# A change to a kernel

A Trainium2 kernel in raw Bass. Each change is traced through the code before it is run; then its result is given, and at the end why.

## The inputs

From the reference program:

~~~python
D_MODEL = 1024
BATCH = 1
SEQ = 256
DEPTH = 2
GRID_W = 64
NA_HEADS = 8
NA_HEAD_DIM = 64
NA_WIDTH = NA_HEADS * NA_HEAD_DIM
NA_KR_MAX = 8
NA_KW = 16
HY_WIDTH = 512
HY_SHORT = 3
HY_POS_BANDS = 16
HY_POS_DIM = 1 + 2 * HY_POS_BANDS
HY_FFN_HIDDEN = 64
HY_DECAY_TARGET = 1e-2
HY_FAST_PCT = 0.3
HY_SLOW_PCT = 1.5
HY_FILTER_SCALE = 0.03
N_BRANCHES = 2
IN_WIDTH = 3 * NA_WIDTH + 3 * HY_WIDTH + N_BRANCHES * D_MODEL
PEER_HEADS = 8
PEER_NKEYS = 128
PEER_N = PEER_NKEYS * PEER_NKEYS
PEER_DKEY = 256
PEER_TOPK = 16
PEER_CHUNK = 128
EPS = 1e-6
kernel_name = "hybrid_na_hyena_peer_encoder"
_drawn_inputs = setup_inputs
def setup_inputs(seed: int = 0) -> dict:
    key = jax.random.key(seed)
    ks = iter(jax.random.split(key, 32))
    def nrm(shape, scale):
        return jax.random.normal(next(ks), shape, jnp.float32) * scale
    return {
        "x": nrm((BATCH, SEQ, D_MODEL), 1.0),
        "norm1_g": 1.0 + nrm((DEPTH, D_MODEL), 0.02),
        "w_in": nrm((DEPTH, D_MODEL, IN_WIDTH), D_MODEL ** -0.5),
        "gate_b": nrm((DEPTH, N_BRANCHES, D_MODEL), 0.02),
        "na_q_g": 1.0 + nrm((DEPTH, NA_HEAD_DIM), 0.02),
        "na_k_g": 1.0 + nrm((DEPTH, NA_HEAD_DIM), 0.02),
        "na_rpb": nrm((DEPTH, NA_HEADS, 2 * NA_KR_MAX - 1, 2 * NA_KW - 1), 0.02),
        "hy_conv_w": nrm((DEPTH, HY_SHORT, 3 * HY_WIDTH), HY_SHORT ** -0.5),
        "hy_conv_b": nrm((DEPTH, 3 * HY_WIDTH), 0.02),
        "hy_w1": nrm((DEPTH, HY_POS_DIM, HY_FFN_HIDDEN), HY_POS_DIM ** -0.5),
        "hy_b1": nrm((DEPTH, HY_FFN_HIDDEN), 0.02),
        "hy_freq": 1.0 + nrm((DEPTH, HY_FFN_HIDDEN), 0.02),
        "hy_w2": nrm((DEPTH, HY_FFN_HIDDEN, HY_FFN_HIDDEN), HY_FFN_HIDDEN ** -0.5),
        "hy_b2": nrm((DEPTH, HY_FFN_HIDDEN), 0.02),
        "hy_w3": nrm((DEPTH, HY_FFN_HIDDEN, 2 * HY_WIDTH), HY_FILTER_SCALE * HY_FFN_HIDDEN ** -0.5),
        "hy_bias": nrm((DEPTH, HY_WIDTH), 1.0),
        "w_up_na": nrm((DEPTH, NA_WIDTH, D_MODEL), NA_WIDTH ** -0.5),
        "w_up_hy": nrm((DEPTH, HY_WIDTH, D_MODEL), HY_WIDTH ** -0.5),
        "w_out": nrm((DEPTH, D_MODEL, D_MODEL), D_MODEL ** -0.5),
        "norm2_g": 1.0 + nrm((DEPTH, D_MODEL), 0.02),
        "peer_wq": nrm((DEPTH, D_MODEL, PEER_HEADS * PEER_DKEY), D_MODEL ** -0.5),
        "peer_subkeys": nrm((DEPTH, PEER_HEADS, 2, PEER_NKEYS, PEER_DKEY // 2), (PEER_DKEY // 2) ** -0.5),
        "peer_u": nrm((DEPTH, PEER_N, D_MODEL), D_MODEL ** -0.5),
        "peer_v": nrm((DEPTH, PEER_N, D_MODEL), D_MODEL ** -0.5),
    }
def setup_inputs(seed=0):
    import zlib
    import numpy as np
    out = dict(_drawn_inputs(seed))
    spreads = {}
    factors = {'gate_b': 8.0,
     'na_q_g': 8.0,
     'na_k_g': 8.0,
     'na_rpb': 8.0,
     'hy_b1': 8.0,
     'hy_freq': 8.0,
     'hy_b2': 8.0,
     'norm2_g': 8.0,
     'peer_wq': 2.918,
     'peer_subkeys': 2.918,
     'peer_u': 3.248,
     'peer_v': 2.905}
    for name, (base, spread) in spreads.items():
        noise = np.random.default_rng([zlib.crc32(name.encode()), seed]).standard_normal(out[name].shape)
        drawn = base * np.exp(spread * noise) if base else spread * noise
        out[name] = __import__('jax').numpy.asarray(drawn.astype(out[name].dtype))
    for name, factor in factors.items():
        out[name] = (out[name] * factor).astype(out[name].dtype)
    return out
~~~

## The kernel

This version passes the check below. Parts that the changes do not touch are left out, as marked.

~~~python
import math
from contextlib import ExitStack
import numpy as np
import concourse.bass as bass
from concourse import mybir
from concourse.alu_op_type import AluOpType as ALU
P = 128
D = 1024
S = 256
DEPTH = 2
GRID_W = 64
ROWS = S // GRID_W
NH = 8
HD = 64
KR_MAX = 8
KW = 16
HW = 512
BANDS = 16
POS = 1 + 2 * BANDS
FFN = 64
PH = 8
NK = 128
TOPK = 16
EPS = 1e-6
KT = D // P
TT = S // P
RING = 4
HT = D // 2
T_QK, T_V, T_HY, T_GATE = 0, 8, 12, 24
T_UP, T_OUT, T_WQ, T_U = 40, 48, 56, 72
T_VT = T_U + NK
TILES = T_VT + NK
# ... lines 33 to 41 left out
TOK = 4
# ... lines 43 to 45 left out
C_G1, C_G2, C_GB, C_QG, C_KG, C_CW, C_CB = 0, 8, 16, 32, 33, 34, 70
N_COLS = 82
QUAD = P // 4
# ... lines 49 to 56 left out
VECTOR_HEAD = 8
# ... lines 58 to 63 left out
TABLE_SCALE = 2.0 ** 12
EXPERT_SCALE = 2.0 ** 8
ROW_SCALE = 2.0 ** 6
PRODUCT_SCALE = ROW_SCALE * TABLE_SCALE
MAGIC = 1.5 * 2.0 ** 23
TWO_PI_HI = 6.28125
# ... lines 70 to 76 stand in the diff
    return sum(not made_by_vector(t) for t in range(tile + 1))
class Signal:
    def __init__(self, sem, per_layer):
        self.sem, self.per_layer = sem, per_layer
    def at(self, layer, count):
        return layer * self.per_layer + count
def encoder_kernel(nc, x_in, stream, subkeys, cols, ffn_cols, w1_in, w2_in, w3_in, skip_in, rpb_in,
                   pos_in, dft_in, decay_in, spread_in, mask_in, mats_in, iota_in, out):
    ctx = ExitStack()
    with ctx:
# ... lines 87 to 90 left out
        def sig(name, per_layer):
            return Signal(sem(name), per_layer)
# ... lines 93 to 103 left out
        iota = sb("iota", [P, P])
        iota_k = sb("iota_k", [P, TOPK])
        eps_col = sb("eps_col", [P, 1])
        iota_t = sb("iota_t", [P, NK, 2], FP16)
        cols_sb = sb("cols_sb", [P, DEPTH, N_COLS])
        half_gate_b = sb("half_gate_b", [P, DEPTH, 16])
# ... lines 110 to 118 left out
        bank = [ctx.enter_context(nc.psum_tensor(f"bank{i}", [P, 512], F32)) for i in range(8)]
        identity, mean_all, by_head = mats[:, 0, :], mats[:, 1, :], mats[:, 2, :]
        experts = arena[:, :].rearrange("p (j t) -> p j t", t=S)
        def part(kb, *dims, dt=F32):
            n = int(np.prod(dims))
            v = arena[:, int(kb * 256):int(kb * 256) + n]
            if dt != F32:
                v = v.bitcast(dt)
            names = "abcd"[:len(dims)]
            if len(dims) > 1:
                sizes = {c: d for c, d in zip(names[1:], dims[1:])}
                v = v.rearrange(f"p ({' '.join(names)}) -> p {' '.join(names)}", **sizes)
            return v
# ... lines 132 to 135 left out
        raw_hi = [None, halves("raw_hi1", 49), halves("raw_hi2", 8)]
        raw_lo = [None, halves("raw_lo1", 24), halves("raw_lo2", 16)]
# ... lines 138 to 145 left out
        v_tok = part(32, TT, HW)
        prod = part(36, TT, 2, HW)
# ... lines 148 to 154 stand in the diff
        w2 = part(73.25, FFN)
        ffn_col = part(73.5, 4)
        bias = part(77, TT, NH, S)
        scores = part(93, 2, TT, S)
        probs = part(97, 2, TT, S)
        qk_tmp = part(93, 3, S)
        spread = part(97, 2, P)
        even_part = part(69, 2, HW)
        probs_T = part(101, 2, TT, S)
        dft = part(105, 4, TT, P)
# ... lines 165 to 167 left out
        pos = part(118, TT, P)
# ... lines 169 to 190 left out
        best_all = part(126, TT, PH * TOPK)
        expd = part(127, TT, PH * TOPK)
        slots = norm_tmp[:, :, :].rearrange("p a b -> p (a b)").rearrange("p (t c s) -> p t c s", t=TT, c=3)
        keys_ps = bank[4][:, 0:NK]
        iota_ps = bank[4][:, NK:NK + TOPK]
        index_ps = bank[4][:, S:2 * S].rearrange("p (h s k) -> p h s k", s=2, k=TOPK)
        second_ps = bank[5][:, 0:PH * TOPK].rearrange("p (h k) -> p h k", k=TOPK)
# ... lines 198 to 203 stand in the diff
        attn_ps = [bank[7][:, 0:S]] * (NH // 2 - 1) + [bank[2][:, S:2 * S]]
        delta = [bank[2], bank[3], bank[4], bank[5]]
# ... lines 206 to 217 left out
        iota_in_sbuf = sem("iota_in_sbuf")
        mats_loaded = sem("mats_loaded")
        x_loaded = [sem(f"x_loaded{b}") for b in range(KT // 2)]
        net_in = sig("net_in", 16 * 4)
# ... lines 222 to 236 left out
        tile_done = sig("tile_done", TILES)
# ... lines 238 to 241 left out
        gate_bias_ready = sem("gate_bias_ready")
# ... lines 243 to 249 left out
        h_made = sig("h_made", KT)
        h_hi_ready = sig("h_hi_ready", KT)
        h_ready = sig("h_ready", KT)
        ffn_done = sig("ffn_done", 2)
        arg_ready = sig("arg_ready", 2)
        sin_done = sig("sin_done", 2)
        tile_copied = sig("tile_copied", 36)
        q2_ready = sig("q2_ready", 2 * PH)
        v_ready = sig("v_ready", 2)
# ... lines 259 to 262 left out
        v_scale_ready = sig("v_scale_ready", 1)
# ... lines 264 to 274 left out
        probs_ready = sig("probs_ready", NH)
        pT_done = sig("pT_done", NH)
# ... lines 277 to 316 left out
        dve_chain = sem("dve_chain")
# ... lines 318 to 323 left out
        def _(sp):
            def load(n, slot):
                sp.dma_start(ring[:, slot, :], stream[bass.ds(n, 1), :, :].rearrange("a p n -> (a p) n")
                             ).then_inc(ring_full[slot].sem, 16)
            def refill(l, i, group, slot):
                tile = (group - 1) * RING + slot
                if group:
                    low_wait(sp, l, i, tile)
                else:
                    low_wait(sp, l - 1, i, TILES + tile)
                load(i * RING + (l * TILES + group * RING + slot), slot)
            def layer_loads(l):
                at = slice(l, l + 1)
                def small(signal, dst, src):
                    sp.dma_start(dst, src).then_inc(signal.sem, 16)
                def offsets(r):
                    qt, p0 = r // 2, (r % 2) * GRID_W
                    small(tables_in, bias[p0:p0 + GRID_W, qt, :, :].rearrange("c h s -> c (h s)"),
                          rpb_in[at, r, :, :, :, :].rearrange("a c h k n -> (a c) (h k n)"))
                if l:
                    sp.wait_ge(x_summed.sem, x_summed.at(l - 1, 1))
# ... lines 345 to 359 left out
                for slot in range(RING):
                    refill(l, 0, 2, slot)
                    if slot == 0:
                        small(table_in, dft, dft_in)
                    elif slot == 2:
                        small(tables_in, mask, mask_in)
                for r in range(ROWS):
                    for slot in (2 * (r % 2), 2 * (r % 2) + 1):
# ... lines 368 to 376 stand in the diff
            def load_x(b):
                two = slice(2 * b, 2 * b + 2)
                sp.dma_start(xT[:, two, :], x_in[:, two, :]).then_inc(x_loaded[b], 16)
            def load_half(tile, half):
                columns = slice(half * HT, (half + 1) * HT)
                sp.dma_start(ring[:, tile, columns], stream[tile:tile + 1, :, columns].rearrange("a p n -> (a p) n")
# ... lines 383 to 392 left out
            sp.dma_start(mats[:, :, :], mats_in).then_inc(mats_loaded, 16)
            load(3, 3)
            sp.dma_start(iota[:, :], iota_in).then_inc(iota_in_sbuf, 16)
# ... lines 396 to 400 left out
            def store(n, b, tokens):
                two = slice(2 * b, 2 * b + 2)
                sp.wait_ge(x_summed.sem, x_summed.at(DEPTH - 1, n))
                sp.dma_start(out[:, two, tokens], xT[:, two, tokens]).then_inc(stored, 16)
# ... lines 405 to 409 left out
            sp.wait_ge(stored, 16 * 6)
        @block.gpsimd
        def _(pool):
            def pool_low(l, i, tile):
                slot = tile % RING
                pool.wait_ge(ring_scaled.sem, ring_scaled.at(l, i * RING + scaled_by_scalar(tile)))
                pool.tensor_tensor(w_lo[:, slot, :], ring[:, slot, :], w_hi[:, slot, :], ALU.subtract
                                   ).then_inc(low_by_pool.sem, 1)
            def head_bias(l, h):
                if h == 0:
                    pool.wait_ge(tables_in.sem, tables_in.at(l, tables_in.per_layer))
                pool.tensor_tensor(bias[:, :, h, :], bias[:, :, h, :],
# ... lines 422 to 428 stand in the diff
                    for s in range(RING):
                        pool_low(l, i, T_U + s)
# ... lines 431 to 440 left out
        def _(act):
            steps = [0]
            def high_wait(l, i, tile):
                slot = ring_full[tile % RING]
                act.wait_ge(slot.sem, slot.at(l, i * 16 + 16 * (tile // RING + 1)))
                if tile >= RING:
                    act.wait_ge(tile_done.sem, tile_done.at(l, i * RING + (tile + 1 - RING)))
                elif l:
                    act.wait_ge(tile_done.sem, tile_done.at(l - 1, TILES + tile + 1 - RING))
            def high_part(l, i, tile):
                high_wait(l, i, tile)
                slot = tile % RING
                nc.scalar.activation(w_hi[:, slot, :], ring[:, slot, :], ACT.Copy, scale=TABLE_SCALE
                                     ).then_inc(hi_ready.sem, 1)
            def scale_tile(tile):
                slot = tile % RING
# ... lines 457 to 467 left out
            act.dma_start(cols_sb[:, :, :], cols).then_inc(cols_in, 16)
            def act_layer(l):
                n_split = [0]
                col = cols_sb[:, l, :]
# ... lines 472 to 476 left out
                def link(ins):
                    steps[0] += 1
                    ins.then_inc(act_chain, 1)
                    act.wait_ge(act_chain, steps[0])
# ... lines 481 to 486 left out
                def split_behind(tile):
                    assert n_split[0] == tile + RING
                    split_next()
                def raw_high(n, k, src):
                    gain = (C_G1, C_G2)[n - 1]
                    nc.scalar.activation(raw_hi[n][:, k, :], src, ACT.Copy,
                                         scale=col[:, gain + k:gain + k + 1]).then_inc(raw_hi_ready.sem, 1)
# ... lines 494 to 522 left out
                def norm_high(n, pairs):
                    for b in pairs:
                        act.wait_ge(h_made.sem, h_made.at(l, (n - 1) * (KT // 2) + b + 1))
                        nc.scalar.activation(act_hi[:, 2 * b:2 * b + 2, :].rearrange("p a t -> p (a t)"),
                                             h_ps[b % 2][:, :], ACT.Copy).then_inc(h_hi_ready.sem, 1)
# ... lines 528 to 559 left out
                for m in range(8):
# ... lines 561 to 564 left out
                    nc.scalar.activation(qk_sq[:, m, :], bank[m % 4][:, 0:S], ACT.Square, scale=1.0 / PRODUCT_SCALE
                                         ).then_inc(tile_copied.sem, 1)
                    split_behind(T_QK + m)
                    if 4 <= m <= 6:
                        norm_high(1, ((0,), (1, 2), (3,))[m - 4])
                def hyena_in(n):
                    if l == 0 and n == 0:
# ... lines 572 to 578 stand in the diff
                    act.wait_ge(arg_ready.sem, arg_ready.at(l, n))
# ... lines 580 to 614 stand in the diff
                    act.wait_ge(scores_ready.sem, scores_ready.at(l, h + 1))
                    for qt in range(TT):
                        last = nc.scalar.activation(probs[:, h % 2, qt, :], scores[:, h % 2, qt, :], ACT.Exp,
                                                    bias=soft[:, h % 2, 0, qt:qt + 1],
                                                    accum_out=soft[:, h % 2, 1, qt:qt + 1])
                        if qt == 0:
                            link(last)
                    last.then_inc(exp_done.sem, 1)
                def keep_even(ri):
                    act.wait_ge(zf_done.sem, zf_done.at(l, 2 * ri + 1))
                    nc.scalar.activation(z_even[:, ri, :], bank[4 + 2 * ri][:, :], ACT.Copy
# ... lines 626 to 631 left out
                if l == 0:
                    act.wait_ge(gate_bias_ready, 1)
                for h in range(NH):
                    gate(2 * h)
                    act.wait_ge(pT_done.sem, pT_done.at(l, h + 1))
                    nc.scalar.activation(probs_T[:, h % 2, :, :], bank[6][:, :].rearrange(
                        "p (k q) -> p k q", k=TT), ACT.Copy).then_inc(pT_ready.sem, 1)
# ... lines 639 to 651 left out
                def merged_high(m):
                    act.wait_ge(merged_sum.sem, merged_sum.at(l, m + 1))
                    dst = act_hi[:, m, :] if m < 4 else merged_hi[:, m - 4, :]
                    nc.scalar.activation(dst, bank[m % 4][:, S:2 * S], ACT.Copy, scale=1.0 / TABLE_SCALE
                                         ).then_inc(merged_hi_ready.sem, 1)
                def mixed_high(ct):
                    act.wait_ge(mixed_made.sem, mixed_made.at(l, ct + 1))
                    nc.scalar.activation(act_hi[:, 4 + ct, :].rearrange("p (t e) -> p e t", e=TT),
                                         bank[4 + ct][:, 0:S].rearrange("p (e t) -> p e t", e=TT), ACT.Copy,
                                         scale=ROW_SCALE).then_inc(mixed_hi_ready.sem, 1)
# ... lines 662 to 689 left out
                for n in range(8):
                    tt, g = n // 4, n % 4
                    act.wait_ge(score_done.sem, score_done.at(l, n + 1))
                    nc.scalar.activation(s_all[:, tt, g * 512:(g + 1) * 512], bank[4 + g][:, :], ACT.Copy,
                                         scale=1.0 / PRODUCT_SCALE).then_inc(score_copied.sem, 1)
# ... lines 695 to 770 left out
        def _(dve):
# ... lines 772 to 775 left out
            def low_part(l, i, tile):
                slot = tile % RING
                dve.wait_ge(hi_ready.sem, hi_ready.at(l, i * RING + (tile + 1)))
                V.scalar_tensor_tensor(w_lo[:, slot, :], ring[:, slot, :], TABLE_SCALE, w_hi[:, slot, :],
                                       ALU.mult, ALU.subtract).then_inc(low_by_vector.sem, 1)
# ... lines 781 to 789 left out
            def dve_layer(l):
                col = cols_sb[:, min(l, DEPTH - 1), :]
                def link(ins):
                    count[0] += 1
                    ins.then_inc(dve_chain, 1)
                    dve.wait_ge(dve_chain, count[0])
# ... lines 796 to 818 left out
                def make_h(n, b):
                    gain = (C_G1, C_G2)[n - 1]
                    if b >= 2:
                        dve.wait_ge(h_ready.sem, h_ready.at(l, (n - 1) * (KT // 2) + b - 1))
# ... lines 823 to 826 left out
                    ins.then_inc(h_made.sem, 1)
                def h_low(n, b):
                    dve.wait_ge(h_hi_ready.sem, h_hi_ready.at(l, (n - 1) * (KT // 2) + b + 1))
                    two = slice(2 * b, 2 * b + 2)
                    V.tensor_tensor(act_lo[:, two, :].rearrange("p a t -> p (a t)"), h_ps[b % 2][:, :],
                                    act_hi[:, two, :].rearrange("p a t -> p (a t)"),
                                    ALU.subtract).then_inc(h_ready.sem, 1)
                def normalised(n, between):
                    make_h(n, 0)
                    make_h(n, 1)
                    between(0)
                    h_low(n, 0)
                    make_h(n, 2)
                    between(1)
                    h_low(n, 1)
                    make_h(n, 3)
                    between(2)
                    h_low(n, 2)
                    between(3)
                    h_low(n, 3)
                def attention_parts(p):
                    dve.wait_ge(pv_done.sem, pv_done.at(l, p + 1))
                    link(V.tensor_scalar(attn_hi[:, p, :], attn_ps[p], 1.0 / TABLE_SCALE, None, ALU.mult))
                    V.scalar_tensor_tensor(attn_lo[:, p, :], attn_ps[p], 1.0 / TABLE_SCALE, attn_hi[:, p, :],
# ... lines 851 to 863 stand in the diff
                    V.tensor_scalar(v_out[:, 1, :], bank[5][:, :], 1.0 / (EXPERT_SCALE * TABLE_SCALE), None, ALU.mult
                                    ).then_inc(sum_by_dve.sem, 1)
                def x_pair(b):
                    return xT[:, 2 * b:2 * b + 2, :].rearrange("p a t -> p (a t)")
                def add_delta(b, dst):
                    dve.wait_ge(delta_done.sem, delta_done.at(l - 1, b + 1))
                    V.tensor_tensor(dst, delta[b][:, :], x_pair(b), ALU.add).then_inc(x_summed.sem, 1)
# ... lines 871 to 875 left out
                if l == DEPTH:
# ... lines 877 to 879 left out
                    for tt in range(TT):
                        for b in (2, 3):
# ... lines 882 to 885 left out
                            dst = xT[:, 2 * b:2 * b + 2, tt * P:(tt + 1) * P]
                            V.tensor_tensor(dst, last_turned(tt, b), dst, ALU.add).then_inc(x_summed.sem, 1)
# ... lines 888 to 917 left out
                for tile in range(RING, VECTOR_HEAD - 1):
                    low_part(l, 0, tile)
                inverse_rms(1)
                low_part(l, 0, VECTOR_HEAD - 1)
                link(V.reciprocal(v_rms[:, 1, :], v_rms[:, 0, :]))
                link(V.scalar_tensor_tensor(v_tmp_ps, v_ms_ps, EPS, v_rms[:, 1, :], ALU.add, ALU.mult))
# ... lines 924 to 933 stand in the diff
                                           ALU.mult, ALU.add).then_inc(taps_added.sem, 1)
                def normalise_qk(n):
                    dve.wait_ge(spread_done.sem, spread_done.at(l, n + 1))
                    gain = C_QG if n < 2 else C_KG
                    V.scalar_tensor_tensor(qk_n[:, 2 * n:2 * n + 2, :].rearrange("p a t -> p (a t)"),
# ... lines 939 to 952 stand in the diff
                                ).then_inc(qk_var_ready.sem, 1)
                dve.wait_ge(qk_root.sem, qk_root.at(l, 1))
# ... lines 955 to 969 stand in the diff
                                ).then_inc(dft_lo_ready.sem, 1)
                conv(2)
                conv(3)
# ... lines 973 to 986 left out
                conv(4)
                conv(5)
                for ri in range(2):
                    dve.wait_ge(even_kept.sem, even_kept.at(l, ri + 1))
                    dve.wait_ge(spec_done.sem, spec_done.at(l, 2 * ri + 2))
                    even, odd = even_part[:, ri, :], bank[5 + 2 * ri][:, :]
# ... lines 993 to 998 stand in the diff
                    link(V.scalar_tensor_tensor(scores[:, h % 2, :, :],
                                                bank[4 + h % 2][:, :].rearrange("p (a t) -> p a t", a=TT),
                                                HD ** -0.5, bias[:, :, h, :], ALU.mult, ALU.add))
                    V.tensor_reduce(soft[:, h % 2, 0, :], scores[:, h % 2, :, :], AX, ALU.max, negate=True
                                    ).then_inc(scores_ready.sem, 1)
                def normalise_probs(h):
                    dve.wait_ge(exp_done.sem, exp_done.at(l, h + 1))
                    link(V.reciprocal(soft[:, h % 2, 2, :], soft[:, h % 2, 1, :]))
                    for qt in range(TT):
                        ins = V.tensor_scalar(probs[:, h % 2, qt, :], probs[:, h % 2, qt, :],
                                              soft[:, h % 2, 2, qt:qt + 1], None, ALU.mult)
                        if qt == 0:
                            link(ins)
                    ins.then_inc(probs_ready.sem, 1)
                conv(6)
                conv(7)
                head_scores(0)
# ... lines 1016 to 1021 stand in the diff
                    if p:
                        attention_parts(p - 1)
                    normalise_probs(2 * p + 1)
# ... lines 1025 to 1037 stand in the diff
                                    ).then_inc(z_lo_ready.sem, 1)
                def mixed_halves(ri):
# ... lines 1040 to 1042 left out
                    link(V.tensor_tensor(first, z_even[:, ri, :], second, ALU.add))
# ... lines 1044 to 1068 left out
                def up_product(m):
                    if m % 2:
                        dve.wait_ge(tile_done.sem, tile_done.at(l, T_UP + m // 2 + 1))
                    else:
                        dve.wait_ge(up_half.sem, up_half.at(l, m // 2 + 1))
                def gated_attention(m):
                    up_product(m)
                    V.scalar_tensor_tensor(merged[:, m, :], gates[:, m, :], 1.0, bank[m % 4][:, 0:S],
                                           ALU.add, ALU.mult).then_inc(up_used.sem, 1)
# ... lines 1078 to 1301 left out
        def _(pe):
            T = nc.tensor
            def pe_layer(l):
# ... lines 1305 to 1320 left out
                def contract(out_, i, tile, wait=None, parts=(act_hi, act_lo)):
                    hi, lo = parts
                    high_ready(i, tile)
                    for k in range(KT):
                        if wait is not None:
                            wait(k)
                        for moving in (hi, lo):
                            T.matmul(out_, weights(w_hi, tile, k), moving[:, k, :], start=(k == 0 and moving is hi),
                                     stop=False, skip_group_check=True)
                    parts_ready(i, tile)
                    for k in range(KT):
                        ins = T.matmul(out_, weights(w_lo, tile, k), hi[:, k, :], start=False, stop=(k == KT - 1),
                                       skip_group_check=True)
                    return ins
                def trunk_part(n):
                    def wait(k):
                        pe.wait_ge(raw_ready.sem, raw_ready.at(l, (n - 1) * KT + k + 1))
                    return wait
# ... lines 1339 to 1347 stand in the diff
                        if l:
                            pe.wait_ge(x_kept.sem, x_kept.at(l - 1, 4))
                        for tt in range(TT):
                            T.matmul(v_ms_ps[:, tt:tt + 1], norm_tmp[:, 1, tt * P:(tt + 1) * P],
                                     mean_all[:, 0:1], start=True, stop=True, skip_group_check=True)
                    T.matmul(bank[4][:, 0:S], mean_all, norm_tmp[:, 1, :], start=True, stop=True,
# ... lines 1354 to 1356 left out
                def spread_scales():
                    for i in range(2):
                        for j in range(4):
                            rows = slice(j * QUAD, (j + 1) * QUAD)
# ... lines 1361 to 1364 left out
                def first_parts(tile, half, high):
                    if l or half:
                        (high_ready if high else parts_ready)(0, tile)
                    else:
                        pe.wait_ge((head_hi if high else head_lo)[tile], 1)
# ... lines 1370 to 1380 left out
                def first_second_halves():
# ... lines 1382 to 1400 left out
                    for tile in range(HEAD):
                        for k in ks[2:]:
                            ins = row_parts(tile, w_hi, raw_lo[1], k, raw_ready)
                        ins.then_inc(tile_done.sem, 1)
                def first_low_rows(tile, half):
# ... lines 1406 to 1409 left out
                    if half:
                        ins.then_inc(tile_done.sem, 1)
# ... lines 1412 to 1430 left out
                for m in range(HEAD, 8):
                    if m < 4 and l:
                        pe.wait_ge(x_kept.sem, x_kept.at(l - 1, m - 1))
                    if m == 7:
                        pe.wait_ge(net_in.sem, net_in.at(l, net_in.per_layer))
# ... lines 1436 to 1481 stand in the diff
                for n in range(4):
                    sd, e = n // TT, n % TT
# ... lines 1484 to 1490 stand in the diff
                    T.matmul(out_, dft_lo[:, ri, e, :], hi, start=False, stop=False)
                    return T.matmul(out_, dft_hi[:, ri, e, :], lo, start=False, stop=True)
# ... lines 1493 to 1497 left out
                def head_pair(p):
                    if p:
                        pe.wait_ge(scores_ready.sem, scores_ready.at(l, 2 * p))
                    for qt in range(TT):
                        for j in range(2):
                            rows = slice(j * HD, (j + 1) * HD)
                            ins = T.matmul(bank[4 + j][:, qt * S:(qt + 1) * S], qk_n[rows, p, qt * P:(qt + 1) * P],
# ... lines 1505 to 1515 stand in the diff
                    pe.wait_ge(z_ready.sem, z_ready.at(l, 1))
                    pe.wait_ge(scores_ready.sem, scores_ready.at(l, NH))
                    for tt in range(TT):
                        for ct in range(4):
                            ins = T.transpose(bank[4 + tt][:, ct * P:(ct + 1) * P],
# ... lines 1521 to 1526 left out
                for h in range(NH):
                    project(T_GATE + 2 * h, 20 + 2 * h)
                    pe.wait_ge(probs_ready.sem, probs_ready.at(l, h + 1))
# ... lines 1530 to 1535 left out
                    ins.then_inc(pT_done.sem, 1)
# ... lines 1537 to 1556 left out
                def up(n, wait=None):
                    for j in (0, 1):
# ... lines 1559 to 1564 left out
                        for k in range(4):
                            if wait is not None:
                                wait(k)
                            first, parts = (0, (attn_hi, attn_lo)) if n < 4 else (4, (act_hi, act_lo))
# ... lines 1569 to 1760 left out
    pos = np.concatenate([t, np.cos(f * w), -np.sin(f * w)], axis=-1).astype(f32)
# ... lines 1762 to 1783 left out
    iota = np.tile(np.arange(P, dtype=f32), (P, 1))
# ... lines 1785 to 1842 left out
~~~

## The check

Each version is built for the chip and then run in the instruction-level simulator with its race detector on. The run must end, and the outputs must be finite and agree with the reference within bounds. A version can fail by a data race, a semaphore race, a deadlock, NaN or inf, wrong values, a read of memory that it has not written, or a refusal by the build. The simulator fills memory that was never written with NaN and refuses most reads of bytes that still belong to an earlier tile. The race detector takes semaphore waits and drains, with what follows from them, as order. Queue order serves between TensorE's matmuls and transposes, except in the row-tile case below; on another engine it does not order a compute instruction's write after an earlier compute instruction's read, whatever the distance. It also counts as data races, when nothing orders them, two engines on one PSUM bank and 32-partition quadrant, reads included; two matmuls from different row tiles of one tiling mode into one bank and quadrant; and two Pool instructions in which different Q7 cores both read or both write the same 16 partitions, the cores being counted from each operand's start partition. A wait on an engine's compute instruction covers its earlier compute instructions. Most reads of SBUF or PSUM bytes last written under another tensor's name are refused, padding included.

## Change 1, to the kernel above

~~~diff
--- before.py
+++ after.py
@@ -70,7 +70,7 @@
 TWO_PI_LO = 2.0 * math.pi - TWO_PI_HI
 PI_BELOW = 3.1415925
 def made_by_vector(tile):
-    return tile < VECTOR_HEAD or tile >= T_VT
+    return tile < VECTOR_HEAD or tile >= T_VT or (T_GATE <= tile < T_UP and tile % 2 == 1)
 def lows_by_engine(tile):
     return sum(made_by_vector(t) == made_by_vector(tile) for t in range(tile + 1))
 def scaled_by_scalar(tile):
@@ -148,7 +148,7 @@
         z_even = part(44, 2, HW)
         u = part(49, 12, S)
         gates = part(61, 16, S)
-        h1, h2, arg, turns = part(61, P), part(62, P), part(63, P), part(64, P)
+        h1, h2, arg = part(61, P), part(62, P), part(63, P)
         w3 = part(65, 2, HW)
         w3_sd = part(69, 2, HW)
         w1 = part(73, FFN)
@@ -198,6 +198,7 @@
         second_of_ps = bank[5][:, P:2 * P]
         weight_ps = bank[4][:, S:S + WEIGHT_PARTS * P]
         v_out = part(8, 4, 512)
+        net_ps, turns = bank[5][:, 0:P], bank[5][:, P:2 * P]
         ms_ps, rms_ps = bank[4][:, 0:S], bank[4][:, S:2 * S]
         v_ms_ps, v_tmp_ps = bank[5][:, 0:TT], bank[5][:, TT:2 * TT]
         h_ps = [bank[6], bank[7]]
@@ -368,9 +369,12 @@
                         refill(l, 0, 3 + r // 2, slot)
                         if slot % 2 == 0:
                             offsets(r)
-                with sp.Fori(0, T_VT // RING + 1 - 5) as i:
+                for group in range(5, T_UP // RING + 1):
                     for slot in range(RING):
-                        refill(l, i, 5, slot)
+                        refill(l, 0, group, slot)
+                with sp.Fori(0, (T_VT - T_UP) // RING) as i:
+                    for slot in range(RING):
+                        refill(l, i, T_UP // RING + 1, slot)
                 with sp.Fori(0, GROUPS - 1 - T_VT // RING) as i:
                     for slot in range(RING):
                         refill(l, i, T_VT // RING + 1, slot)
@@ -422,7 +426,8 @@
                                    mask.unsqueeze(1).to_broadcast([P, TT, S]), ALU.add).then_inc(bias_ready.sem, 1)
             def pool_layer(l):
                 for tile in range(VECTOR_HEAD, T_U):
-                    pool_low(l, 0, tile)
+                    if not made_by_vector(tile):
+                        pool_low(l, 0, tile)
                     if MASK_AT <= tile < MASK_AT + NH:
                         head_bias(l, tile - MASK_AT)
                 with pool.Fori(0, NK // RING) as i:
@@ -572,7 +577,7 @@
                         act.wait_ge(taps_scaled, 1)
                     tile_wait(T_HY + n)
                     middle, shift = C_CW + 3 * n + 1, C_CB + n
-                    nc.scalar.activation(u[:, n, :], bank[n % 4][:, 0:S], ACT.Identity, scale=col[:, middle:middle + 1],
+                    nc.scalar.activation(u[:, n, :], bank[(n + 2) % 4][:, 0:S], ACT.Identity, scale=col[:, middle:middle + 1],
                                          bias=col[:, shift:shift + 1]).then_inc(tile_copied.sem, 1)
                     split_behind(T_HY + n)
                 def sine(n, dst):
@@ -580,35 +585,37 @@
                     nc.scalar.activation(dst, arg, ACT.Sin).then_inc(sin_done.sem, 1)
                 split_behind(T_V)
                 split_behind(T_V + 1)
+                split_behind(T_V + 2)
                 act.wait_ge(qk_var_ready.sem, qk_var_ready.at(l, 1))
                 root(qk_tmp, rms_ps, P, qk_root.sem)
                 sine(1, h1)
-                split_behind(T_V + 2)
                 split_behind(T_V + 3)
                 act.wait_ge(v_scale_ready.sem, v_scale_ready.at(l, 1))
                 for tt in range(TT):
-                    nc.scalar.activation(v_tok[:, tt, :], bank[6 + tt][:, :], ACT.Copy,
+                    nc.scalar.activation(v_tok[:, tt, :], bank[tt][:, :], ACT.Copy,
                                          scale=v_rms[:, 2, tt:tt + 1]).then_inc(v_ready.sem, 1)
+                for n in range(2):
+                    hyena_in(n)
                 sine(2, h2)
                 act.wait_ge(table_in.sem, table_in.at(l, table_in.per_layer))
                 nc.scalar.activation(dft_hi, dft[:, 0:2, :, :], ACT.Copy).then_inc(dft_hi_ready.sem, 1)
-                for n in range(4):
+                for n in range(2, 5):
                     hyena_in(n)
                 for n in range(4):
                     act.wait_ge(filters_ready.sem, filters_ready.at(l, n + 1))
                     nc.scalar.activation(filters_hi[:, n, :], filters[:, n // TT, n % TT, :], ACT.Copy
                                          ).then_inc(filters_hi_ready.sem, 1)
-                for n in range(4, 7):
+                for n in range(5, 8):
                     hyena_in(n)
                 for ri in range(2):
                     act.wait_ge(spec_done.sem, spec_done.at(l, 2 * ri + 1))
                     nc.scalar.activation(even_part[:, ri, :], bank[4 + 2 * ri][:, :], ACT.Copy
                                          ).then_inc(even_kept.sem, 1)
-                for n in range(7, 10):
+                for n in range(8, 10):
                     hyena_in(n)
                 def gate(m):
                     tile_wait(T_GATE + m)
-                    nc.scalar.activation(gates[:, m, :], bank[m % 4][:, 0:S], ACT.Tanh, scale=0.5 / PRODUCT_SCALE,
+                    nc.scalar.activation(gates[:, m, :], bank[(m + 2) % 4][:, 0:S], ACT.Tanh, scale=0.5 / PRODUCT_SCALE,
                                          bias=half_gate_b[:, l, m:m + 1]).then_inc(tile_copied.sem, 1)
                     split_behind(T_GATE + m)
                 def head_exp(h):
@@ -851,13 +858,13 @@
                                            ALU.mult, ALU.subtract).then_inc(attn_ready.sem, 1)
                 def sine_argument(n, b):
                     dve.wait_ge(ffn_done.sem, ffn_done.at(l, n))
-                    link(V.tensor_scalar(arg, bank[5][:, 0:P], ffn_col[:, b:b + 1], ffn_col[:, 1:2],
+                    link(V.tensor_scalar(arg, net_ps, ffn_col[:, b:b + 1], ffn_col[:, 1:2],
                                          ALU.add, ALU.mult))
                     link(V.tensor_scalar(turns, arg, 1.0 / (2.0 * math.pi), MAGIC, ALU.mult, ALU.add))
                     link(V.tensor_scalar(turns, turns, MAGIC, None, ALU.subtract))
                     link(V.scalar_tensor_tensor(arg, turns, -TWO_PI_HI, arg, ALU.mult, ALU.add))
-                    link(V.scalar_tensor_tensor(arg, turns, -TWO_PI_LO, arg, ALU.mult, ALU.add))
-                    V.tensor_scalar(arg, arg, PI_BELOW, -PI_BELOW, ALU.min, ALU.max
+                    link(V.scalar_tensor_tensor(turns, turns, -TWO_PI_LO, arg, ALU.mult, ALU.add))
+                    V.tensor_scalar(arg, turns, PI_BELOW, -PI_BELOW, ALU.min, ALU.max
                                     ).then_inc(arg_ready.sem, 1)
                 def sum_copy():
                     dve.wait_ge(v_sum.sem, v_sum.at(l - 1, 1))
@@ -924,10 +931,14 @@
                 link(V.scalar_tensor_tensor(v_tmp_ps, v_tmp_ps, -0.5, v_rms[:, 1, :], ALU.mult, ALU.mult))
                 V.scalar_tensor_tensor(v_rms[:, 2, :], v_tmp_ps, 1.5, v_rms[:, 1, :], ALU.add, ALU.mult
                                        ).then_inc(v_scale_ready.sem, 1)
-                normalised(1, lambda s: None)
+                def first_sine(s):
+                    if s == 1:
+                        dve.wait_ge(net_in.sem, net_in.at(l, net_in.per_layer))
+                        sine_argument(1, 0)
+                normalised(1, first_sine)
                 def conv(n):
                     dve.wait_ge(tile_copied.sem, tile_copied.at(l, 8 + n + 1))
-                    w, rows = C_CW + 3 * n, bank[n % 4]
+                    w, rows = C_CW + 3 * n, bank[(n + 2) % 4]
                     link(V.scalar_tensor_tensor(u[:, n, 1:S], rows[:, 0:S - 1], col[:, w:w + 1], u[:, n, 1:S],
                                                 ALU.mult, ALU.add))
                     V.scalar_tensor_tensor(u[:, n, 0:S - 1], rows[:, 1:S], col[:, w + 2:w + 3], u[:, n, 0:S - 1],
@@ -939,14 +950,6 @@
                                            qk_raw[:, 2 * n:2 * n + 2, :].rearrange("p a t -> p (a t)"),
                                            col[:, gain:gain + 1], bank[4 + n][:, :], ALU.mult, ALU.mult
                                            ).then_inc(qk_ready.sem, 1)
-                if l == 0:
-                    dve.wait_ge(iota_in_sbuf, 16)
-                    V.tensor_copy(iota_k[:, :], iota[:, 0:TOPK])
-                    V.tensor_copy(iota_t[:, :, :], iota[:, :].unsqueeze(2).to_broadcast([P, NK, 2]))
-                    V.tensor_scalar(half_gate_b[:, :, :], cols_sb[:, :, C_GB:C_GB + 16], 0.5, None, ALU.mult
-                                    ).then_inc(gate_bias_ready, 1)
-                dve.wait_ge(net_in.sem, net_in.at(l, net_in.per_layer))
-                sine_argument(1, 0)
                 dve.wait_ge(ss_done.sem, ss_done.at(l, 1))
                 link(V.tensor_tensor(rms_ps, ms_ps, norm_tmp[:, 2, :], ALU.mult))
                 V.tensor_tensor(rms_ps, rms_ps, norm_tmp[:, 2, :], ALU.mult
@@ -955,15 +958,15 @@
                 link(refine(qk_tmp, rms_ps, ms_ps, ms_ps, P))
                 V.tensor_tensor(qk_tmp[:, 2, :], ms_ps, norm_tmp[:, 2, :], ALU.mult
                                 ).then_inc(qk_scale_ready.sem, 1)
-                dve.wait_ge(sin_done.sem, sin_done.at(l, 1))
-                sine_argument(2, 2)
                 dve.wait_ge(taps_in.sem, taps_in.at(l, taps_in.per_layer))
                 V.tensor_tensor(w3_sd[:, 0, :], w3[:, 0, :], w3[:, 1, :], ALU.add)
                 V.tensor_tensor(w3_sd[:, 1, :], w3[:, 0, :], w3[:, 1, :], ALU.subtract
                                 ).then_inc(w3_ready.sem, 1)
+                dve.wait_ge(sin_done.sem, sin_done.at(l, 1))
+                sine_argument(2, 2)
+                conv(0)
                 for n in range(4):
                     normalise_qk(n)
-                conv(0)
                 conv(1)
                 dve.wait_ge(dft_hi_ready.sem, dft_hi_ready.at(l, 1))
                 V.tensor_tensor(dft_lo, dft[:, 0:2, :, :], dft_hi.bitcast(F32), ALU.subtract
@@ -993,6 +996,12 @@
                     V.tensor_tensor(spectrum[:, ri, 0, :], even, odd, ALU.add)
                     first, second = (odd, even) if ri else (even, odd)
                     V.tensor_tensor(spectrum[:, ri, 1, :], first, second, ALU.subtract).then_inc(spec_ready.sem, 1)
+                if l == 0:
+                    dve.wait_ge(iota_in_sbuf, 16)
+                    V.tensor_copy(iota_k[:, :], iota[:, 0:TOPK])
+                    V.tensor_copy(iota_t[:, :, :], iota[:, :].unsqueeze(2).to_broadcast([P, NK, 2]))
+                    V.tensor_scalar(half_gate_b[:, :, :], cols_sb[:, :, C_GB:C_GB + 16], 0.5, None, ALU.mult
+                                    ).then_inc(gate_bias_ready, 1)
                 def head_scores(h):
                     dve.wait_ge(scores_done.sem, scores_done.at(l, h + 1))
                     dve.wait_ge(bias_ready.sem, bias_ready.at(l, h + 1))
@@ -1016,6 +1025,7 @@
                 head_scores(1)
                 conv(8)
                 conv(9)
+                low_part(l, 0, T_GATE + 1)
                 conv(10)
                 normalise_probs(0)
                 for p in range(NH // 2):
@@ -1025,13 +1035,16 @@
                     if p + 1 < NH // 2:
                         if p == 0:
                             conv(11)
+                            low_part(l, 0, T_GATE + 3)
                         head_scores(2 * p + 2)
                         head_scores(2 * p + 3)
                         if p == 0:
                             dve.wait_ge(taps_added.sem, taps_added.at(l, 12))
                             V.tensor_tensor(zT[:, :, :], u[:, 4:8, :], u[:, 8:12, :], ALU.mult
                                             ).then_inc(z_ready.sem, 1)
+                        low_part(l, 0, T_GATE + 4 * p + 5)
                         normalise_probs(2 * p + 2)
+                        low_part(l, 0, T_GATE + 4 * p + 7)
                 for tt in range(TT):
                     dve.wait_ge(z_hi_ready.sem, z_hi_ready.at(l, tt + 1))
                     V.tensor_tensor(z_lo[:, tt, :], bank[4 + tt][:, :], z_hi[:, tt, :].bitcast(F32), ALU.subtract
@@ -1339,9 +1352,14 @@
                 def project(tile, m, wait=None, parts=(act_hi, act_lo)):
                     if 12 <= m < 24:
                         pe.wait_ge(taps_added.sem, taps_added.at(l, m - 11))
+                    elif 10 <= m < 12:
+                        pe.wait_ge(v_ready.sem, v_ready.at(l, m - 9))
+                    elif 8 <= m < 10:
+                        pe.wait_ge(tile_copied.sem, tile_copied.at(l, m - 1))
                     elif m >= 4:
                         pe.wait_ge(tile_copied.sem, tile_copied.at(l, m - 3))
-                    contract(bank[m % 4][:, 0:S], 0, tile, wait=wait, parts=parts).then_inc(tile_done.sem, 1)
+                    at = bank[(m if m < 8 else m + 2) % 4][:, 0:S]
+                    contract(at, 0, tile, wait=wait, parts=parts).then_inc(tile_done.sem, 1)
                 def mean_square(n):
                     pe.wait_ge(sum_ready.sem, sum_ready.at(l, n))
                     if n == 1:
@@ -1436,46 +1454,46 @@
                     project(T_QK + m, m, first_mean if m == 4 else None, raw_parts(1))
                 pe.wait_ge(v_scale_ready.sem, v_scale_ready.at(l, 1))
                 for e in range(TT):
-                    ins = T.matmul(bank[5][e * FFN:(e + 1) * FFN, 0:P], w1[0:POS, :], pos[0:POS, e, :],
+                    ins = T.matmul(net_ps[e * FFN:(e + 1) * FFN, :], w1[0:POS, :], pos[0:POS, e, :],
                                    start=True, stop=True)
                 ins.then_inc(ffn_done.sem, 1)
+                pe.wait_ge(tile_copied.sem, tile_copied.at(l, 6))
                 for n in range(4):
-                    if n == 1:
+                    if n == 3:
                         pe.wait_ge(tile_copied.sem, tile_copied.at(l, 8))
+                        pe.wait_ge(h_made.sem, h_made.at(l, KT // 2))
                         for i in range(2):
                             for j in range(4):
                                 ins = T.matmul(bank[4][j * QUAD:(j + 1) * QUAD, 0:S], head_columns(i),
                                                qk_sq[:, 2 * j + i, :], start=(i == 0), stop=(i == 1))
                         ins.then_inc(ss_done.sem, 1)
-                    if n == 0:
-                        pe.wait_ge(h_ready.sem, h_ready.at(l, KT // 2))
                     parts_ready(0, T_V + n)
                     for half in range(2):
                         k, columns = 2 * n + half, slice(half * HT, (half + 1) * HT)
                         high, low = (w_[:, (T_V + n) % RING, columns] for w_ in (w_hi, w_lo))
                         for tt in range(TT):
                             tokens = slice(tt * P, (tt + 1) * P)
-                            T.matmul(bank[6 + tt][:, :], raw_hi[1][:, k, tokens], high, start=(k == 0), stop=False)
-                            T.matmul(bank[6 + tt][:, :], raw_hi[1][:, k, tokens], low, start=False, stop=False)
-                            ins = T.matmul(bank[6 + tt][:, :], raw_lo[1][:, k, tokens], high, start=False,
+                            T.matmul(bank[tt][:, :], raw_hi[1][:, k, tokens], high, start=(k == 0), stop=False)
+                            T.matmul(bank[tt][:, :], raw_hi[1][:, k, tokens], low, start=False, stop=False)
+                            ins = T.matmul(bank[tt][:, :], raw_lo[1][:, k, tokens], high, start=False,
                                            stop=(k == KT - 1))
                     ins.then_inc(tile_done.sem, 1)
-                    if n == 3:
-                        pe.wait_ge(arg_ready.sem, arg_ready.at(l, 1))
-                        pe.wait_ge(sin_done.sem, sin_done.at(l, 1))
-                        for e in range(TT):
-                            rows = slice(e * FFN, (e + 1) * FFN)
-                            ins = T.matmul(bank[5][rows, 0:P], w2[rows, :], h1[rows, :], start=True, stop=True)
-                        ins.then_inc(ffn_done.sem, 1)
+                pe.wait_ge(h_ready.sem, h_ready.at(l, KT // 2))
                 project(T_HY, 8)
                 project(T_HY + 1, 9)
+                pe.wait_ge(arg_ready.sem, arg_ready.at(l, 1))
+                pe.wait_ge(sin_done.sem, sin_done.at(l, 1))
+                for e in range(TT):
+                    rows = slice(e * FFN, (e + 1) * FFN)
+                    ins = T.matmul(net_ps[rows, :], w2[rows, :], h1[rows, :], start=True, stop=True)
+                ins.then_inc(ffn_done.sem, 1)
+                project(T_HY + 2, 10)
                 pe.wait_ge(qk_scale_ready.sem, qk_scale_ready.at(l, 1))
                 pe.wait_ge(arg_ready.sem, arg_ready.at(l, 2))
-                pe.wait_ge(v_ready.sem, v_ready.at(l, 2))
                 pe.wait_ge(taps_in.sem, taps_in.at(l, taps_in.per_layer))
                 spread_scales()
-                project(T_HY + 2, 10)
-                project(T_HY + 3, 11)
+                for n in range(3, 5):
+                    project(T_HY + n, 8 + n)
                 pe.wait_ge(sin_done.sem, sin_done.at(l, 2))
                 pe.wait_ge(w3_ready.sem, w3_ready.at(l, 1))
                 pe.wait_ge(qk_ready.sem, qk_ready.at(l, 4))
@@ -1484,7 +1502,7 @@
                     rows = slice(e * FFN, (e + 1) * FFN)
                     T.matmul(bank[4 + n][:, :], h2[rows, :], w3_sd[rows, sd, :], start=True, stop=True
                              ).then_inc(taps_done.sem, 1)
-                for n in range(4, 7):
+                for n in range(5, 8):
                     project(T_HY + n, 8 + n)
                 def transformed(out_, ri, e, hi, lo):
                     T.matmul(out_, dft_hi[:, ri, e, :], hi, start=True, stop=False)
@@ -1505,11 +1523,10 @@
                                            qk_n[rows, 4 + p, :], start=True, stop=True)
                             if qt:
                                 ins.then_inc(scores_done.sem, 1)
-                project(T_HY + 7, 15)
                 project(T_HY + 8, 16)
+                project(T_HY + 9, 17)
                 pe.wait_ge(spec_ready.sem, spec_ready.at(l, 2))
                 head_pair(0)
-                project(T_HY + 9, 17)
                 project(T_HY + 10, 18)
                 project(T_HY + 11, 19)
                 def turn_mixed():
~~~

### Trace

**1. Hunks in order.**
- `made_by_vector`: odd tiles 25, 27, …, 39 move from Pool to Vector.
- `turns` leaves arena slot 64 for `bank[5][:, P:2*P]`; `net_ps` names `bank[5][:, 0:P]`.
- SP: groups 5 to 10 are unrolled, then a loop runs over the rest.
- Pool skips odd gate tiles.
- Scalar: hyena and gate reads use `bank[(n + 2) % 4]`; V copies read banks 0 and 1; hyena_in, splits and sines are reordered.
- Vector: the first sine sits inside `normalised(1, …)`; conv banks shift; iota and gate bias move after the spectra; `w3_sd`, second sine and `conv(0)` move; eight `low_part` calls are added.
- TensorE: `project` gets a new bank map and waits; V goes to banks 0 and 1; the net and hyena order changes.

**2. Ring refills.** T_UP = 40 and T_VT = 200. The static groups are `range(5, 11)`. The loop has 160/4 = 40 trips from group 11: trip 0 waits on tiles 40..43, trip 20 on 120..123, trip 39 on 196..199 and loads group 50. The next loop starts at `T_VT // RING + 1` = 51. Nothing is skipped, and tiles 40..199 all belong to Pool, so `i * RING` advances evenly. The odd tiles lie only in the unrolled part. The helpers count by `made_by_vector`; `low_wait`, `parts_ready` and `split_next` are not printed.

**3. Does each odd low part have its high part in time, without a cycle?** Tile 25 is split behind T_HY+9 = 21, in `hyena_in(9)`; Vector asks for it after `conv(9)`. Tile 27 is split behind hyena 11 and asked for after `conv(11)`. In the pair loop, p=0 asks for 29, split behind gate 1. Gate 1 belongs to head 0, and `probs_ready` 1 has been given. It then asks for 31, behind gate 3 of head 1; `normalise_probs(1)` came before. At p=1, 33 follows gate 5 (head 2, whose probs were normalised at p=0) and 35 follows gate 7 (head 3, just normalised). At p=2, 37 and 39 follow gates 9 and 11 (heads 4 and 5, both normalised). No request needs a later Vector instruction. All eight offsets 1, 3, …, 15 occur once.

**4. May Vector overwrite w_lo that TensorE still reads?** `low_part` waits only on `hi_ready`. The high part itself waited `tile_done … (tile + 1 - RING)`, which for tile 29 is 26 tiles, so tile 25 is consumed. The order is transitive.

**5. First sine inside the normalisation.** At s=1 Vector has issued `make_h` 0, 1, 2 and waits `ffn_done` 1. TensorE must finish m=7, which needs `tile_copied` 4 and `net_in`. Scalar at m=5 needs `h_made` 3, already given; only m=6 needs `h_made` 4. TensorE then waits `tile_copied` 6, incremented by the m=5 copy before its `norm_high`. There is no cycle.

**6. Bank 5.** TensorE writes `net_ps` after `v_scale_ready`, behind Vector's `v_ms_ps` and `v_tmp_ps` work. Vector reads it after `ffn_done`. The second net product waits `arg_ready` 1, behind the last access to `turns`. `spread_scales` waits `arg_ready` 2. Are the operands legal? Each instruction has one tensor input in PSUM (`turns`) and the other, `arg`, in SBUF, with fp32 outputs; the Trainium skill's PSUM page allows Vector one PSUM tensor input. `turns` is written by the second step before any read.

**7. Banks 4, 6 and 7.** The `ss` product writes bank 4 after `h_made` 4, so every `make_h` read of bank 4 is past. TensorE waits `h_ready` 4 before hyena 0, so the later `spread_scales` on banks 6 and 7 finds `h_ps` finished.

**8. V in banks 0 and 1.** Their last users are m=4 and m=5; `tile_copied` 6 covers both. Tile 11's completion is covered for Scalar by `split_behind(T_V + 3)`, whose high_wait asks for 12 done tiles.

**9. Hyena and gate banks.** Project 8 takes bank 2 and waits copy 7 (m=6); 9 takes bank 3, copy 8; 10 takes bank 0, `v_ready` 1; 11 takes bank 1, `v_ready` 2; 12 takes bank 2 and waits `taps_added` 1, which is `conv(0)` on `(0+2)%4` = 2. Project 23 takes bank 1 and waits conv 11−0 via `taps_added` 12, needed because hyena 11 is m=19, bank 1; `taps_added` 12 covers that. Project 24 takes bank 2, waits copy 21, gate 0 on bank 2. Project 35 waits copy 32, gate 11 on bank 1. All match.

**10. Order around hyena.** Project 12 needs `conv(0)`, now ahead of `normalise_qk`. `conv(0)` needs hyena 0, before `sine(2)` on Scalar. `sine_argument(2, 2)` needs `ffn_done` 2, after project 9; the Vector signals waited for on that path, `h_ready` 4, `arg_ready` 1 and, through `sin_done` 1, `qk_var_ready` 1, come earlier in Vector's order. Projects 13 to 15 need convs 1 to 3, which precede the filters. Projects 16 and 17 need convs 4 and 5, before the spectra. `conv(6)` follows the spectra, and 18 follows `spec_ready`. The sequence closes.

**11. Gate bias.** It is written after the spectra. Scalar waits `gate_bias_ready` before gate 0, and none of the even copies before it needs that bias.

**12. Bank 2 and the last attention pair.** `attn_ps[3]` is in bank 2, now shared with gate 12 instead of 14. `gate(12)` precedes the probs_T copy of head 6 on Scalar, and its `pT_ready` count is what that head's product consumes, so that read is covered.

**13. The up products.** `gated_attention` reads `bank[m % 4]`. Gates 12..15 now end in banks 2, 3, 0, 1. Outputs 0 and 1 follow gates 14 and 15 rather than 12 and 13. A wait counted per output, such as 33 + m, would leave output 1 beside gate 15's read. The waits of `up` and what precedes it are left out, so nothing printed shows that fault or excludes it.

**14. Weighing.** No printed line fails. The riskiest new accesses are V into banks 0 and 1, closed by `tile_copied.at(l, 6)`, and `turns` in bank 5, closed by `arg_ready` 2 before `spread_scales`. The remaining danger is a bank race between gate 15 and the up products in unprinted waits. The forecast is a pass, with a data race as the alternative.

Verdict before the run: it passes the check (chance of passing: 69 in 100).

### Result

The version passed the check.

## Why change 1 passed

A near version failed with a data race:

~~~text
PsumBankConflict: PSUM bank conflict (core 0): DVE WRITE(bank2) and the earlier Activation READ(bank2) both use PSUM bank 2, partitions 0-31, and nothing orders them: the earlier instruction is Activation instruction #48 and engine DVE is only synchronized with Activation instructions through #40.
Prior Instruction I-968 : ACT Activation out=[dt.float32@arena_set+5632:[[32768, 128], [1, 256]]] in=[dt.float32@bank2_set:[[512, 128], [1, 256]], 0, 0.000003814697265625, 0] func=ActivationFunctionType.Square  update:S[tile_copied]++1
[cut]
~~~

From that version to this one (the hunks that bear on the fault; 4 others are left out):

~~~diff
--- before.py
+++ after.py
@@ -200,5 +199,5 @@
         weight_ps = bank[4][:, S:S + WEIGHT_PARTS * P]
         v_out = part(8, 4, 512)
-        net_ps, angle, turns = bank[3][:, S:S + P], bank[2][:, S:S + P], bank[2][:, S + P:2 * S]
+        net_ps, turns = bank[5][:, 0:P], bank[5][:, P:2 * P]
         ms_ps, rms_ps = bank[4][:, 0:S], bank[4][:, S:2 * S]
         v_ms_ps, v_tmp_ps = bank[5][:, 0:TT], bank[5][:, TT:2 * TT]
@@ -584,5 +583,5 @@
                 def sine(n, dst):
                     act.wait_ge(arg_ready.sem, arg_ready.at(l, n))
-                    nc.scalar.activation(dst, angle, ACT.Sin).then_inc(sin_done.sem, 1)
+                    nc.scalar.activation(dst, arg, ACT.Sin).then_inc(sin_done.sem, 1)
                 split_behind(T_V)
                 split_behind(T_V + 1)
@@ -867,6 +864,6 @@
                     link(V.tensor_scalar(turns, turns, MAGIC, None, ALU.subtract))
                     link(V.scalar_tensor_tensor(arg, turns, -TWO_PI_HI, arg, ALU.mult, ALU.add))
-                    link(V.scalar_tensor_tensor(arg, turns, -TWO_PI_LO, arg, ALU.mult, ALU.add))
-                    V.tensor_scalar(angle, arg, PI_BELOW, -PI_BELOW, ALU.min, ALU.max
+                    link(V.scalar_tensor_tensor(turns, turns, -TWO_PI_LO, arg, ALU.mult, ALU.add))
+                    V.tensor_scalar(arg, turns, PI_BELOW, -PI_BELOW, ALU.min, ALU.max
                                     ).then_inc(arg_ready.sem, 1)
                 def sum_copy():
@@ -1458,4 +1453,5 @@
                         pe.wait_ge(net_in.sem, net_in.at(l, net_in.per_layer))
                     project(T_QK + m, m, first_mean if m == 4 else None, raw_parts(1))
+                pe.wait_ge(v_scale_ready.sem, v_scale_ready.at(l, 1))
                 for e in range(TT):
                     ins = T.matmul(net_ps[e * FFN:(e + 1) * FFN, :], w1[0:POS, :], pos[0:POS, e, :],
@@ -1492,8 +1488,10 @@
                     ins = T.matmul(net_ps[rows, :], w2[rows, :], h1[rows, :], start=True, stop=True)
                 ins.then_inc(ffn_done.sem, 1)
+                project(T_HY + 2, 10)
                 pe.wait_ge(qk_scale_ready.sem, qk_scale_ready.at(l, 1))
+                pe.wait_ge(arg_ready.sem, arg_ready.at(l, 2))
                 pe.wait_ge(taps_in.sem, taps_in.at(l, taps_in.per_layer))
                 spread_scales()
-                for n in range(2, 5):
+                for n in range(3, 5):
                     project(T_HY + n, 8 + n)
                 pe.wait_ge(sin_done.sem, sin_done.at(l, 2))
~~~

The easiest place to break is the scratch of the first sine, whose Vector writes now fall while Scalar still squares the q/k outputs. In the near version `turns` and `angle` lay in `bank[2][:, S:...]`. `ffn_done` 1 follows `project` with m = 7, which waits only for `tile_copied` 4. That covers the Square of m = 2, but not the one of m = 6, which also reads bank 2. The message shows a Square reading bank 2 and a DVE write there; by elimination the reader is m = 6, and the writer is likely the first write of `turns`. Disjoint columns do not help. The check and the Trainium skill's PSUM page both take bank and 32-partition quadrant as the unit.

This version has `net_ps, turns = bank[5][:, 0:P], bank[5][:, P:2 * P]`, and Scalar reads `arg` in SBUF, so no Square of the q/k outputs shares that bank. TensorE enters bank 5 after `v_scale_ready`, behind Vector's `v_ms_ps` and `v_tmp_ps`. Vector enters after `ffn_done`. The second net product waits for `arg_ready` 1, and `spread_scales` waits for `arg_ready` 2. Removing any of these waits alone is not run.

On a chip. No chip run of this version is shown, and a pass in the simulator leaves that open.

The trace in hindsight. The forecast was right. Step 6 decided it: it put `turns` in bank 5 and ordered both sides. It did not weigh the Squares of m = 4 to 7 in banks 0 to 3, the conflict the near version met. Its words "Each instruction has one tensor input in PSUM (`turns`)" are false: of six instructions four read `turns`, the first reads `net_ps`, and the second reads only `arg` in SBUF. At most one PSUM input still holds. Steps 2, 3, 7, 12 and 13 leaned partly on left-out helpers, gate order, `make_h` or `up` waits. For this checker, the pass settles step 13's doubt about gate 15 and the up products.

To carry over. When scratch moves into a PSUM bank or a computation moves earlier, list every engine's accesses to that whole bank and quadrant at the new time, and check that the semaphore count waited on reaches the last one.
